# Start-up of the trunk: first weight unit loaded and split in four parts, parameter loads moved to the ScalarE queue, opening transposes and first norm interleaved with the parts

A Trainium2 kernel in raw Bass, reviewed for correctness before it was run.

## The reference

~~~python
import jax, jax.numpy as jnp
from jax import lax
import numpy as np
D_MODEL = 1024
BATCH = 1
SEQ = 256
DEPTH = 2
CHUNK = 64
EPS = 1e-6
HG_HEADS = 4
HG_DK = 128
HG_DV = 128
HG_WIDTH = HG_HEADS * HG_DV
SW_HEADS = 8
KV_HEADS = 2
GROUP = SW_HEADS // KV_HEADS
HEAD_DIM = 64
SW_WIDTH = SW_HEADS * HEAD_DIM
KV_WIDTH = KV_HEADS * HEAD_DIM
WINDOW = 128
W_CHUNKS = WINDOW // CHUNK
IN_WIDTH = 4 * HG_WIDTH + SW_WIDTH + 2 * KV_WIDTH + 2 * D_MODEL
D_FF = 3584
N_EXPERTS = 8
TOP_K = 2
N_DENSE = (DEPTH + 1) // 2
N_MOE = DEPTH // 2
PLE_DIM = 256
kernel_name = "hybrid_hgrn2_swa_moe_trunk"
def rms_norm(x, gain):
    xf = x.astype(jnp.float32)
    y = xf * lax.rsqrt(jnp.mean(xf * xf, axis=-1, keepdims=True) + EPS)
    return (y * gain.astype(jnp.float32)).astype(x.dtype)
def swiglu(h, wg, wu, wd):
    return (jax.nn.silu(h @ wg) * (h @ wu)) @ wd
def hgrn2_mixer(q, f_logit, inp, g, lb, norm_gain):
    B, S, _ = q.shape
    nc = S // CHUNK
    f = lb + (1.0 - lb) * jax.nn.sigmoid(f_logit.astype(jnp.float32))
    logf = jnp.log(f)
    k = 1.0 - f
    qf = jax.nn.silu(q.astype(jnp.float32))
    def to_chunks(t, d):
        return t.reshape(B, nc, CHUNK, HG_HEADS, d).transpose(1, 0, 3, 2, 4)
    tri = jnp.tril(jnp.ones((CHUNK, CHUNK), dtype=bool))
    def step(state, xs):
        qc, kc, ic, lfc = xs
        b = jnp.cumsum(lfc, axis=2)
        b_last = b[:, :, -1:, :]
        o_inter = jnp.einsum('bhtk,bhkv->bhtv', qc * jnp.exp(b), state)
        diff = b[:, :, :, None, :] - b[:, :, None, :, :]
        decay = jnp.exp(jnp.where(tri[:, :, None], diff, -jnp.inf))
        scores = jnp.einsum('bhtk,bhsk,bhtsk->bhts', qc, kc, decay)
        o_intra = jnp.einsum('bhts,bhsv->bhtv', scores, ic)
        new_state = (jnp.exp(b_last[:, :, 0, :])[..., None] * state
                     + jnp.einsum('bhsk,bhsv->bhkv', kc * jnp.exp(b_last - b), ic))
        return new_state, o_inter + o_intra
    init = jnp.zeros((B, HG_HEADS, HG_DK, HG_DV), jnp.float32)
    _, o = lax.scan(step, init, (to_chunks(qf, HG_DK), to_chunks(k, HG_DK),
                                 to_chunks(inp.astype(jnp.float32), HG_DV),
                                 to_chunks(logf, HG_DK)))
    o = o.transpose(1, 0, 3, 2, 4).reshape(B, S, HG_HEADS, HG_DV)
    o = rms_norm(o, norm_gain.reshape(HG_HEADS, HG_DV)).reshape(B, S, HG_WIDTH)
    return (o * jax.nn.silu(g.astype(jnp.float32))).astype(q.dtype)
def swa_mixer(q, k, v, q_gain, k_gain, sinks):
    B, S, _ = q.shape
    nc = S // CHUNK
    scale = HEAD_DIM ** -0.5
    q = rms_norm(q.reshape(B, S, SW_HEADS, HEAD_DIM), q_gain).astype(jnp.float32) * scale
    k = rms_norm(k.reshape(B, S, KV_HEADS, HEAD_DIM), k_gain).astype(jnp.float32)
    v = v.reshape(B, S, KV_HEADS, HEAD_DIM).astype(jnp.float32)
    pad = (W_CHUNKS - 1) * CHUNK
    def band(t):
        tp = jnp.pad(t, ((0, 0), (pad, 0), (0, 0), (0, 0)))
        tp = tp.reshape(B, nc + W_CHUNKS - 1, CHUNK, KV_HEADS, HEAD_DIM)
        return jnp.concatenate([tp[:, j:j + nc] for j in range(W_CHUNKS)], axis=2)
    qb = q.reshape(B, nc, CHUNK, KV_HEADS, GROUP, HEAD_DIM)
    kb, vb = band(k), band(v)
    s = jnp.einsum('bnqhgd,bnkhd->bnhgqk', qb, kb)
    key_chunk = (jnp.arange(nc)[:, None]
                 + (jnp.arange(W_CHUNKS * CHUNK) // CHUNK)[None, :] - (W_CHUNKS - 1))
    valid = key_chunk >= 0
    s = jnp.where(valid[None, :, None, None, None, :], s, -jnp.inf)
    sink = jnp.broadcast_to(
        sinks.astype(jnp.float32).reshape(KV_HEADS, GROUP)[None, None, :, :, None, None],
        s.shape[:-1] + (1,))
    probs = jax.nn.softmax(jnp.concatenate([s, sink], axis=-1), axis=-1)[..., :-1]
    o = jnp.einsum('bnhgqk,bnkhd->bnqhgd', probs, vb)
    return o.reshape(B, S, SW_WIDTH).astype(q.dtype)
def moe_swiglu(h, w_router, wg, wu, wd):
    B, S, D = h.shape
    t = h.reshape(B * S, D)
    logits = (t @ w_router).astype(jnp.float32)
    top_vals, top_idx = lax.top_k(logits, TOP_K)
    w = jax.nn.softmax(top_vals, axis=-1)
    gates = jnp.sum(jax.nn.one_hot(top_idx, N_EXPERTS, dtype=jnp.float32) * w[..., None], axis=1)
    def expert(acc, xs):
        g_e, wg_e, wu_e, wd_e = xs
        return acc + g_e[:, None].astype(t.dtype) * swiglu(t, wg_e, wu_e, wd_e), None
    acc, _ = lax.scan(expert, jnp.zeros_like(t), (gates.T, wg, wu, wd))
    return acc.reshape(B, S, D)
def setup_inputs(seed: int = 0) -> dict:
    key = jax.random.key(seed)
    ks = jax.random.split(key, 24)
    f32 = jnp.float32
    def nrm(k, shape, fan_in):
        return jax.random.normal(k, shape, f32) * fan_in ** -0.5
    def gain(k, shape):
        return 1.0 + 0.02 * jax.random.normal(k, shape, f32)
    return {
        "x": jax.random.normal(ks[0], (BATCH, SEQ, D_MODEL), f32),
        "p": jax.random.normal(ks[1], (DEPTH, BATCH, SEQ, PLE_DIM), f32),
        "lb_logits": jax.random.normal(ks[2], (DEPTH, HG_WIDTH), f32),
        "g_mix": gain(ks[3], (DEPTH, D_MODEL)),
        "w_in": nrm(ks[4], (DEPTH, D_MODEL, IN_WIDTH), D_MODEL),
        "q_norm": gain(ks[5], (DEPTH, HEAD_DIM)),
        "k_norm": gain(ks[6], (DEPTH, HEAD_DIM)),
        "sinks": 0.5 * jax.random.normal(ks[7], (DEPTH, SW_HEADS), f32),
        "hgrn_norm": gain(ks[8], (DEPTH, HG_WIDTH)),
        "w_pa": nrm(ks[9], (DEPTH, HG_WIDTH, D_MODEL), HG_WIDTH),
        "w_pb": nrm(ks[10], (DEPTH, SW_WIDTH, D_MODEL), SW_WIDTH),
        "w_o": nrm(ks[11], (DEPTH, D_MODEL, D_MODEL), D_MODEL),
        "g_ffn": gain(ks[12], (DEPTH, D_MODEL)),
        "w_dense_gate": nrm(ks[13], (N_DENSE, D_MODEL, D_FF), D_MODEL),
        "w_dense_up": nrm(ks[14], (N_DENSE, D_MODEL, D_FF), D_MODEL),
        "w_dense_down": nrm(ks[15], (N_DENSE, D_FF, D_MODEL), D_FF),
        "w_router": nrm(ks[16], (N_MOE, D_MODEL, N_EXPERTS), D_MODEL),
        "w_moe_gate": nrm(ks[17], (N_MOE, N_EXPERTS, D_MODEL, D_FF), D_MODEL),
        "w_moe_up": nrm(ks[18], (N_MOE, N_EXPERTS, D_MODEL, D_FF), D_MODEL),
        "w_moe_down": nrm(ks[19], (N_MOE, N_EXPERTS, D_FF, D_MODEL), D_FF),
        "g_ple": gain(ks[20], (DEPTH, D_MODEL)),
        "w_ple_gate": nrm(ks[21], (DEPTH, D_MODEL, D_MODEL), D_MODEL),
        "w_ple_up": nrm(ks[22], (DEPTH, PLE_DIM, D_MODEL), PLE_DIM),
    }
def reference(x, p, lb_logits, g_mix, w_in, q_norm, k_norm, sinks, hgrn_norm,
              w_pa, w_pb, w_o, g_ffn, w_dense_gate, w_dense_up, w_dense_down,
              w_router, w_moe_gate, w_moe_up, w_moe_down, g_ple, w_ple_gate, w_ple_up):
    lb_soft = jax.nn.softmax(lb_logits.astype(jnp.float32), axis=0)
    lb_all = jnp.cumsum(lb_soft, axis=0) - lb_soft[0]
    sizes = [HG_WIDTH] * 4 + [SW_WIDTH, KV_WIDTH, KV_WIDTH, D_MODEL, D_MODEL]
    split_points = np.cumsum(sizes)[:-1].tolist()
    for i in range(DEPTH):
        h = rms_norm(x, g_mix[i])
        proj = h @ w_in[i]
        qa, fa, ia, ga, qb, kb, vb, gate_a, gate_b = jnp.split(proj, split_points, axis=-1)
        ya = hgrn2_mixer(qa, fa, ia, ga, lb_all[i], hgrn_norm[i])
        yb = swa_mixer(qb, kb, vb, q_norm[i], k_norm[i], sinks[i])
        merged = (jax.nn.sigmoid(gate_a) * (ya @ w_pa[i])
                  + jax.nn.sigmoid(gate_b) * (yb @ w_pb[i]))
        x = x + merged @ w_o[i]
        h2 = rms_norm(x, g_ffn[i])
        if i % 2 == 0:
            j = i // 2
            x = x + swiglu(h2, w_dense_gate[j], w_dense_up[j], w_dense_down[j])
        else:
            j = i // 2
            x = x + moe_swiglu(h2, w_router[j], w_moe_gate[j], w_moe_up[j], w_moe_down[j])
        gate_p = jax.nn.sigmoid(rms_norm(x, g_ple[i]) @ w_ple_gate[i])
        x = x + gate_p * (p[i].astype(x.dtype) @ w_ple_up[i])
    return x
_drawn_inputs = setup_inputs
def setup_inputs(seed=0):
    import zlib
    import numpy as np
    out = dict(_drawn_inputs(seed))
    spreads = {}
    factors = {'q_norm': 6.389, 'k_norm': 3.697, 'sinks': 8.0, 'g_ple': 8.0}
    for name, (base, spread) in spreads.items():
        noise = np.random.default_rng([zlib.crc32(name.encode()), seed]).standard_normal(out[name].shape)
        drawn = base * np.exp(spread * noise) if base else spread * noise
        out[name] = __import__('jax').numpy.asarray(drawn.astype(out[name].dtype))
    for name, factor in factors.items():
        out[name] = (out[name] * factor).astype(out[name].dtype)
    return out
~~~

## The kernel before

This version passed the check below.

Parts that the change does not touch are left out, as marked.

~~~python
from contextlib import ExitStack
import concourse.bass as bass
from concourse import mybir
ALU = mybir.AluOpType
ACT = mybir.ActivationFunctionType
F32 = mybir.dt.float32
F32R = mybir.dt.float32r
I32 = mybir.dt.int32
U8 = mybir.dt.uint8
AX_X = mybir.AxisListType.X
P = 128
BANK = 512
EPS = 1e-6
CHUNK = 64
HEADS = 4
SW_HEADS = 8
KV_HEADS = 2
HEAD_DIM = 64
TOP_K = 2
RAW_SLOTS = 6
SLOTS = 3
UNIT = 2048
MASKED = -1e30
F_LEAST = 1e-19
def build_trunk(nc, x_in, p_in, lb_logits, g_mix, w_in, q_norm, k_norm, sinks, hgrn_norm, w_pa, w_pb, w_o,
                g_ffn, w_dense_gate, w_dense_up, w_dense_down, w_router, w_moe_gate, w_moe_up, w_moe_down,
                g_ple, w_ple_gate, w_ple_up, out):
    _, SEQ, D = x_in.shape
    DEPTH = p_in.shape[0]
    PLE = p_in.shape[3]
    IN = w_in.shape[2]
    D_FF = w_dense_gate.shape[2]
    EXPERTS = w_moe_gate.shape[1]
    TILES = SEQ // P
    KD = D // P
    HW = HEADS * P
    SW = SW_HEADS * HEAD_DIM
    KV = KV_HEADS * HEAD_DIM
    STEPS = D_FF // BANK
    EXTRA = 3
    ITEMS = EXPERTS + EXTRA + 1
# ... lines 42 to 46 left out
    F, Q, G, QA, KVA, I, GATES = range(7)
    IN_COLUMNS = [(HW, BANK), (0, BANK), (3 * HW, BANK), (4 * HW, BANK), (4 * HW + SW, 2 * KV), (2 * HW, BANK)]
    COLUMN_BANK = [4, 2, 0, 2, 0, 2, 0, 0, 0, 0]
    IN_COLUMNS += [(4 * HW + SW + 2 * KV + c * BANK, BANK) for c in range(2 * D // BANK)]
    OUTS = len(IN_COLUMNS) * TILES
    PER_STEP = 2 * KD * BANK // UNIT + BANK // P * D // UNIT
    G_UNITS = KD * BANK // UNIT
    D_UNITS = BANK // P * D // UNIT
    PER_ITEM = STEPS * PER_STEP
# ... lines 56 to 65 left out
    MIX_UNITS = [in_units(i) + wide_units(w_pa[i]) + wide_units(w_pb[i]) + wide_units(w_o[i]) for i in range(DEPTH)]
    PLE_UNITS = [wide_units(w_ple_gate[i]) + wide_units(w_ple_up[i]) for i in range(DEPTH)]
    IN_UNITS = len(in_units(0))
    COLUMN_UNIT = [sum(KD * width // UNIT for _, width in IN_COLUMNS[:c]) for c in range(len(IN_COLUMNS) + 1)]
    GATE_UNITS = D * D // P // UNIT
    PA_AT, PB_AT = IN_UNITS, IN_UNITS + 2
    WO_AT = IN_UNITS + 4
# ... lines 73 to 75 left out
    def down_units(w, step):
        kt = BANK // P
        return [rows(w, step * kt + k0, UNIT // D) for k0 in range(0, kt, UNIT // D)]
    def mixer_units(gate, up, down):
        units = []
        for s in range(STEPS):
            units += column_units(gate, s) + column_units(up, s)
            if s:
                units += down_units(down, s - 1)
        return units + down_units(down, STEPS - 1)
    DENSE_UNITS = mixer_units(w_dense_gate[0], w_dense_up[0], w_dense_down[0])
    MIX0 = 0
    DENSE0 = len(MIX_UNITS[0])
    PLE0 = DENSE0 + len(DENSE_UNITS)
    MIX1 = PLE0 + len(PLE_UNITS[0])
    UP1 = MIX1 + len(MIX_UNITS[1])
    MOE = UP1 + 1
    MIX_AT = [MIX0, MIX1]
    END = MOE + GATE_UNITS
    LEVEL_HALF = [64, 32, 16, 8, 4, 2, 1, 128]
    LEVEL_COUNT = len(LEVEL_HALF)
    TASKS = [(0, 0, 8), (1, 0, 4), (1, 4, 4)]
    OUT_PRODUCTS = 5
    P_BANK = [4, 7]
    OUT_BANK = [2, 2, 6]
    NORM_BANK = [0, 0, 4]
    def item_gate(s):
        return 0 if s == 0 else 2 * G_UNITS + (s - 1) * PER_STEP
    def item_up(s):
        return item_gate(s) + G_UNITS
    def item_down(s):
        return item_up(s + 1) + G_UNITS if s + 1 < STEPS else PER_ITEM - D_UNITS
    with ExitStack() as ctx:
        def sb(name, shape, dt=F32):
            return ctx.enter_context(nc.sbuf_tensor(name, shape, dt))
        def sem(name):
            return ctx.enter_context(nc.semaphore(name))
        raw = sb("raw", [P, RAW_SLOTS, UNIT])
        w_hi = sb("w_hi", [P, SLOTS, UNIT], F32R)
        w_lo = sb("w_lo", [P, SLOTS, UNIT], F32R)
        x = sb("x", [P, TILES, D])
        normed = sb("normed", [P, TILES, D])
        hT = [sb("hT_hi", [P, KD, SEQ], F32R), sb("hT_lo", [P, KD, SEQ], F32R)]
# ... lines 119 to 153 left out
        LEVELS = [64, 32, 16, 8, 4, 2, 1]
# ... lines 155 to 185 left out
        chosen = sb("chosen", [P, TILES, EXPERTS])
        gate_w = sb("gate_w", [P, TILES, EXPERTS])
        top = sb("top", [P, TILES])
        place = sb("place", [P, TILES, EXPERTS])
        over = sb("over", [P, EXPERTS])
        over_before = sb("over_before", [P, EXPERTS])
        extra_of = sb("extra_of", [P, EXTRA, EXPERTS])
        item_place = sb("item_place", [P, TILES, ITEMS])
        item_gate_w = sb("item_gate_w", [P, TILES, ITEMS])
        item_expert = sb("item_expert", [P, ITEMS])
        item_expert_i = sb("item_expert_i", [P, ITEMS], I32)
        n_items = sb("n_items", [P, 1])
        n_items_i = sb("n_items_i", [P, 1], I32)
        ps = ctx.enter_context(nc.psum_tensor("ps", [P, 8, BANK], F32))
        GATE, UP, TRA, TRB = 4, 5, 6, 7
        def banks(b, n=1):
            return ps[:, b:b + n, :].rearrange("p b n -> p (b n)")
        x_loaded = sem("x_loaded")
        params_loaded = sem("params_loaded")
        p_loaded = sem("p_loaded")
        raw_filled = [sem(f"raw{s}_filled") for s in range(RAW_SLOTS)]
        high_ready = sem("high_ready")
        low_ready = sem("low_ready")
        units_used = sem("units_used")
        pool_constants = sem("pool_constants")
        vector_constants = sem("vector_constants")
        params_transposed = sem("params_transposed")
        params_ready = sem("params_ready")
        lb_exps = sem("lb_exps")
        lb_diffs = sem("lb_diffs")
        vector_step = sem("vector_step")
        pool_step = sem("pool_step")
        squares_ready = sem("squares_ready")
        rstd_ready = sem("rstd_ready")
        normed_ready = sem("normed_ready")
        x_transposed = sem("x_transposed")
        router_loaded = sem("router_loaded")
        router_high = sem("router_high")
        pb_tile0 = sem("pb_tile0")
        out_tile0 = sem("out_tile0")
        pick_gates_ready = sem("pick_gates_ready")
        hT_high = sem("hT_high")
        hT_ready = sem("hT_ready")
# ... lines 229 to 298 left out
        ple_up_tile0 = sem("ple_up_tile0")
        ple_up_taken = sem("ple_up_taken")
        stored = sem("stored")
        MIX_GAIN, FFN_GAIN, PLE_GAIN = 0, DEPTH * KD, 2 * DEPTH * KD
        HGRN_GAIN = 3 * DEPTH * KD
        LB_AT = HGRN_GAIN + DEPTH * HEADS
        Q_GAIN = LB_AT + DEPTH * HEADS
        K_GAIN = Q_GAIN + DEPTH
        PARAM_ROWS = K_GAIN + DEPTH
        PARAM_DMAS = 3 + 2 + 4
        block = ctx.enter_context(nc.Block())
        @block.sync
        def _(sp):
            for t in range(TILES):
                sp.dma_start(x[:, t, :], x_in[0, t * P:(t + 1) * P, :]).then_inc(x_loaded, 16)
            def load_unit(n, source, items=0):
                if n >= RAW_SLOTS:
                    sp.wait_ge(low_ready, n - RAW_SLOTS + 1 + items * PER_ITEM)
                k = source.shape[1]
                dst = raw[:, n % RAW_SLOTS, :].rearrange("p (k n) -> p k n", k=k)
                sp.dma_start(dst, source).then_inc(raw_filled[n % RAW_SLOTS], 16)
            load_unit(0, MIX_UNITS[0][0])
            for base, w in ((MIX_GAIN, g_mix), (FFN_GAIN, g_ffn), (PLE_GAIN, g_ple)):
                sp.dma_start(param_rows[base:base + DEPTH * KD, :],
                             w.rearrange("l (k p) -> (l k) p", p=P)).then_inc(params_loaded, 16)
            for base, w in ((HGRN_GAIN, hgrn_norm), (LB_AT, lb_logits)):
                sp.dma_start(param_rows[base:base + DEPTH * HEADS, :],
                             w.rearrange("l (h p) -> (l h) p", p=P)).then_inc(params_loaded, 16)
            for base, w in ((Q_GAIN, q_norm), (K_GAIN, k_norm)):
                for half in range(2):
                    sp.dma_start(param_rows[base:base + DEPTH, half * HEAD_DIM:(half + 1) * HEAD_DIM],
                                 w).then_inc(params_loaded, 16)
            load_unit(1, MIX_UNITS[0][1])
            sp.dma_start(router[:, :, :], w_router[0].rearrange("(k p) e -> p k e", p=P)).then_inc(router_loaded, 16)
            sp.dma_start(sink_row[:, :, :], sinks.unsqueeze(0).to_broadcast([P, DEPTH, SW_HEADS])).then_inc(router_loaded, 16)
            def load_p(layer):
                sp.dma_start(p_tok[:, :, :], p_in[layer, 0].rearrange("(t p) d -> p t d", p=P)).then_inc(p_loaded, 16)
            load_p(0)
            for n, source in list(enumerate(MIX_UNITS[0] + DENSE_UNITS + PLE_UNITS[0]))[2:]:
                load_unit(n, source)
            sp.wait_ge(p_transposed, 1)
            load_p(1)
            for n, source in enumerate(MIX_UNITS[1] + PLE_UNITS[1][GATE_UNITS:]):
                load_unit(MIX1 + n, source)
            for n, source in enumerate(mixer_units(w_moe_gate[0, 0], w_moe_up[0, 0], w_moe_down[0, 0])):
                load_unit(MOE + n, source)
            sp.wait_ge(routed, 1)
            count = sp.value_load(n_items_i[0:1, 0:1], min_val=EXPERTS, max_val=EXPERTS + EXTRA)
            with sp.Fori(1, count) as t:
                e = sp.value_load(item_expert_i[0:1, bass.ds(t, 1)], min_val=0, max_val=EXPERTS - 1)
                def expert(w):
                    return w[0, bass.ds(e, 1), :, :].rearrange("e k n -> (e k) n")
                for n, source in enumerate(mixer_units(expert(w_moe_gate), expert(w_moe_up), expert(w_moe_down))):
# ... lines 352 to 354 left out
            for t in range(TILES):
                sp.wait_ge(x_updated, TILES * 4 + t + 1)
                sp.dma_start(out[0, t * P:(t + 1) * P, :], x[:, t, :]).then_inc(stored, 16)
            sp.wait_ge(stored, 16 * TILES)
        @block.gpsimd
        def _(pool):
# ... lines 361 to 372 left out
            def norm_rstd(n):
                pool.wait_ge(squares_ready, TILES * (n + 1))
                link(nc.gpsimd.tensor_scalar(meansq[:, :], sumsq[:, :], 1.0 / D, EPS, ALU.mult, ALU.add))
                nc.gpsimd.tensor_tensor(rstd[:, :], meansq[:, :], minus_half[:, 0:TILES], ALU.pow).then_inc(rstd_ready, 1)
# ... lines 377 to 389 left out
        def _(act_e):
            split = [0]
            def keep_up(used, items=0, end=None):
                while split[0] < (used + SLOTS if end is None else min(used + SLOTS, end)):
                    n = split[0]
                    act_e.wait_ge(raw_filled[n % RAW_SLOTS], 16 * (n // RAW_SLOTS + 1) + items * (16 * PER_ITEM // RAW_SLOTS))
                    if n >= SLOTS:
                        act_e.wait_ge(units_used, n - SLOTS + 1 + items * PER_ITEM)
                    nc.scalar.activation(w_hi[:, n % SLOTS, :], raw[:, n % RAW_SLOTS, :], ACT.Copy).then_inc(high_ready, 1)
                    split[0] += 1
            def take_p(layer):
                act_e.wait_ge(p_transposed, layer + 1)
                nc.scalar.activation(inner[0][:, 0:PLE * TILES], banks(P_BANK[layer]), ACT.Copy).then_inc(pT_high, 1)
            def norm(n, gain, used, items=0):
                for k in range(KD):
                    if k % 2 == 0:
                        act_e.wait_ge(x_transposed, 4 * n + k // 2 + 1)
                    nc.scalar.activation(hT[0][:, k, :], banks(NORM_BANK[n % 3] + k // 2)[:, k % 2 * SEQ:(k % 2 + 1) * SEQ],
                                         ACT.Copy, scale=params[:, gain + k:gain + k + 1]).then_inc(hT_high, 1)
                if n == 4:
                    take_p(1)
                else:
                    keep_up(used, items, END if n == 5 else None)
                for t in range(TILES):
                    nc.scalar.activation(normed[:, t, :], x[:, t, :], ACT.Square,
                                         accum_out=sumsq[:, t:t + 1]).then_inc(squares_ready, 1)
                keep_up(used, items, END if n == 5 else None)
            def mixer(layer):
                base = MIX_AT[layer]
                tasks = len(TASKS) * layer
                def take(c, dst, func, of_heads=False):
# ... lines 421 to 423 left out
                    for t in range(TILES):
                        src = banks(COLUMN_BANK[c] + t)[:, 0:IN_COLUMNS[c][1]]
                        if of_heads:
                            src = src.rearrange("p (g h d) -> p g h d", g=KV_HEADS, d=HEAD_DIM)
                        nc.scalar.activation(dst(t), src, func, scale=rstd[:, t:t + 1]).then_inc(proj_taken, 1)
                def take_gates(c):
                    take(c, lambda t: branch[:, t, (c - GATES) * BANK:(c - GATES + 1) * BANK], ACT.Copy)
# ... lines 431 to 443 left out
                def take_probs(a):
                    act_e.wait_ge(sw_probs_transposed, tasks + a + 1)
                    nc.scalar.activation(sw_pT, banks(2, 2), ACT.Copy).then_inc(sw_pT_ready, 1)
                act_e.wait_ge(rstd_ready, 3 * layer + 1)
                take(F, lambda t: f_tok[:, t, :], ACT.Sigmoid)
# ... lines 449 to 456 left out
                act_e.wait_ge(proj_taken, layer * OUTS + TILES * (KVA + 1))
                nc.scalar.activation(sw_sq[:, :, :], qkv[:, :, 0:SW + KV], ACT.Square).then_inc(sw_squares, 1)
                level_exp(2)
                keep_up(base + 9)
# ... lines 461 to 474 left out
                act_e.wait_ge(hgrn_out, TILES * (layer + 1))
                nc.scalar.activation(level_tile[0], banks(TRA, 2), ACT.Square).then_inc(hgrn_squares, 1)
                take_probs(1)
                take_gates(GATES + 2)
# ... lines 479 to 482 left out
                for h in range(HEADS):
                    nc.scalar.activation(innerT[0][:, h, :], banks(GATE, 2)[:, h * SEQ:(h + 1) * SEQ], ACT.Copy,
                                         scale=params[:, g0 + h:g0 + h + 1]).then_inc(yaT_high, 1)
                take_probs(2)
                take_gates(GATES + 3)
                keep_up(base + 19)
                for h in range(2):
                    act_e.wait_ge(yb_transposed, 2 * layer + h + 1)
                    nc.scalar.activation(hT[0][:, 2 * h:2 * h + 2, :], banks(GATE + h).rearrange("p (h t) -> p h t", h=2),
                                         ACT.Copy).then_inc(ybT_high, 1)
                nc.scalar.activation(branch[:, :, 0:D], branch[:, :, 0:D], ACT.Sigmoid).then_inc(branch_ready, 1)
                keep_up(base + PB_AT)
                nc.scalar.activation(branch[:, :, D:2 * D], branch[:, :, D:2 * D], ACT.Sigmoid).then_inc(branch_ready, 1)
                keep_up(base + WO_AT - 1)
                for g in range(4):
                    act_e.wait_ge(merged_transposed, 4 * layer + g + 1)
                    nc.scalar.activation(hT[0][:, 2 * g:2 * g + 2, :], banks(g).rearrange("p (k t) -> p k t", k=2),
                                         ACT.Copy).then_inc(mergedT_high, 1)
                keep_up(base + WO_AT + GATE_UNITS - 1)
            def dense():
                act_e.wait_ge(rstd_ready, 2)
                for s in range(STEPS):
                    keep_up(DENSE0 + item_gate(s) + G_UNITS - 1)
                    act_e.wait_ge(units_used, DENSE0 + item_gate(s) + G_UNITS)
                    for t in range(TILES):
                        nc.scalar.activation(act[t], banks(4 + t), ACT.Silu, scale=rstd[:, t:t + 1]).then_inc(silu_done, 1)
                    keep_up(DENSE0 + (item_down(s - 1) + D_UNITS if s else item_up(s) + G_UNITS) - 1)
                    for t in range(TILES):
                        act_e.wait_ge(act_transposed, TILES * s + t + 1)
                        nc.scalar.activation(innerT[0][:, :, t * P:(t + 1) * P], banks(6 + t).rearrange("p (k t) -> p k t", k=4),
                                             ACT.Copy).then_inc(actT_high, 1)
                keep_up(PLE0 - 1)
            def take_ple_up(t):
                if t == 0:
                    act_e.wait_ge(ple_up_tile0, 1)
                else:
                    act_e.wait_ge(units_used, UP1 + 1)
                nc.scalar.activation(ple_up[:, t, :], banks(2 * t, 2), ACT.Copy).then_inc(ple_up_taken, 1)
            def experts():
                act_e.wait_ge(rstd_ready, 5)
                for t in range(TILES):
                    nc.scalar.activation(normed[:, t, :], x[:, t, :], ACT.Copy, scale=rstd[:, t:t + 1]).then_inc(normed_ready, 1)
                act_e.wait_ge(top_ready, 1)
                nc.scalar.activation(gate_w[:, :, :], gate_w[:, :, :], ACT.Exp).then_inc(route_exps, 1)
                for t in range(TILES):
                    take_ple_up(t)
                def gathered_high(count):
                    for k in range(KD):
                        if k % 4 == 0:
                            act_e.wait_ge(gathered, count * 2 + (k // 4 - 1))
                        nc.scalar.activation(hT[0][:, k, 0:P], banks(GATE, 2)[:, k * P:(k + 1) * P], ACT.Copy,
                                             scale=params[:, FFN_GAIN + KD + k:FFN_GAIN + KD + k + 1]).then_inc(gatheredT_high, 1)
                gathered_high(1)
                keep_up(MOE)
                act_e.wait_ge(routed, 1)
                count = act_e.value_load(n_items_i[0:1, 0:1], min_val=EXPERTS, max_val=EXPERTS + EXTRA)
                with act_e.Fori(0, count) as t:
                    def actT_high_part(s):
                        act_e.wait_ge(item_act_transposed, t * STEPS + s + 1)
                        nc.scalar.activation(innerT[0][:, :, 0:P], banks(TRA).rearrange("p (k t) -> p k t", k=4),
                                             ACT.Copy).then_inc(item_actT_high, 1)
                    for s in range(STEPS):
                        keep_up(MOE + item_gate(s) + G_UNITS, t)
# ... lines 546 to 554 left out
                    for half in range(2):
# ... lines 556 to 558 left out
                            act_e.wait_ge(units_used, t * PER_ITEM + MOE + PER_ITEM)
                        nc.scalar.activation(y_item[:, half * BANK:(half + 1) * BANK], banks(half),
                                             ACT.Copy).then_inc(item_y_taken, 1)
                    keep_up(MOE + PER_ITEM, t)
                split[0] -= PER_ITEM
                return count
            def embedding(layer, items=0):
                base, end = (PLE0, None) if layer == 0 else (MOE, END)
                norm(3 * layer + 2, PLE_GAIN + layer * KD, base, items)
                if layer == 0:
                    take_p(0)
                nc.scalar.activation(lb_tmp[:, 0, :], ones[:, 0:HEADS], ACT.Sigmoid)
                keep_up(base + GATE_UNITS - 1, items, end)
                act_e.wait_ge(rstd_ready, 3 * layer + 3)
                for t in range(TILES):
                    if layer and t == 0:
                        act_e.wait_ge(out_tile0, OUT_PRODUCTS)
                    else:
                        act_e.wait_ge(units_used, base + GATE_UNITS + items * PER_ITEM)
                    nc.scalar.activation(ple_gate[:, t, :], banks(2 * t, 2), ACT.Sigmoid,
                                         scale=rstd[:, t:t + 1]).then_inc(ple_gate_ready, 1)
            act_e.wait_ge(pool_constants, 1)
            nc.scalar.activation(lb_tmp[:, 0, :], ones[:, 0:HEADS], ACT.Copy)
            keep_up(MIX0 + 1 - SLOTS)
            act_e.wait_ge(params_ready, 1)
            norm(0, MIX_GAIN, MIX0)
            act_e.wait_ge(router_loaded, 32)
            nc.scalar.activation(router_parts[:, :, 0, :], router[:, :, :], ACT.Copy).then_inc(router_high, 1)
            keep_up(MIX0 + 1)
            act_e.wait_ge(lb_diffs, 1)
            nc.scalar.activation(lb_tmp[:, 1:3, :], lb_tmp[:, 1:3, :], ACT.Exp).then_inc(lb_exps, 1)
            mixer(0)
            norm(1, FFN_GAIN, DENSE0)
            dense()
            embedding(0)
            norm(3, MIX_GAIN + KD, MIX1)
            mixer(1)
            norm(4, FFN_GAIN + KD, UP1)
            embedding(1, experts())
        @block.vector
        def _(dve):
            steps = [0]
            def link(ins):
                steps[0] += 1
                ins.then_inc(vector_step, 1)
                dve.wait_ge(vector_step, steps[0])
            split = [0]
            def keep_up(used, items=0, end=None):
                while split[0] < (used + SLOTS if end is None else min(used + SLOTS, end)):
                    n = split[0]
                    dve.wait_ge(high_ready, n + 1 + items * PER_ITEM)
                    nc.vector.tensor_tensor(w_lo[:, n % SLOTS, :], raw[:, n % RAW_SLOTS, :],
                                            w_hi[:, n % SLOTS, :].bitcast(F32), ALU.subtract).then_inc(low_ready, 1)
                    split[0] += 1
            def low(part, full, cols):
                return nc.vector.tensor_tensor(part[1][cols], full, part[0][cols].bitcast(F32), ALU.subtract)
            def first_constants():
                dve.wait_ge(pool_constants, 1)
                nc.vector.tensor_tensor(ident[:, :], int_a, int_b, ALU.is_equal).then_inc(vector_constants, 1)
                dve.wait_ge(params_transposed, 1)
                nc.vector.memset(sw_mask[:, :], 0.0)
                nc.vector.tensor_copy(params[:, 0:PARAM_ROWS], banks(TRB)[:, 0:PARAM_ROWS]).then_inc(params_ready, 1)
                dve.wait_ge(params_ready, 1)
            def constants():
# ... lines 623 to 641 left out
                nc.vector.tensor_tensor(lb_tmp[:, 1, :], l0, lb_tmp[:, 0, :], ALU.subtract)
                nc.vector.tensor_tensor(lb_tmp[:, 2, :], l1, lb_tmp[:, 0, :], ALU.subtract).then_inc(lb_diffs, 1)
                dve.wait_ge(lb_exps, 1)
                link(nc.vector.tensor_tensor(lb_tmp[:, 3, :], lb_tmp[:, 1, :], lb_tmp[:, 2, :], ALU.add))
# ... lines 646 to 651 left out
                link(nc.vector.tensor_scalar(lb_rest[:, :, :], lb[:, :, :], -1.0, 1.0, ALU.mult, ALU.add))
            def norm_low(n, gain):
                for k in range(KD):
                    dve.wait_ge(hT_high, KD * n + k // 2 * 2 + 2)
                    last = nc.vector.scalar_tensor_tensor(hT[1][:, k, :],
                                                          banks(NORM_BANK[n % 3] + k // 2)[:, k % 2 * SEQ:(k % 2 + 1) * SEQ],
                                                          params[:, gain + k:gain + k + 1], hT[0][:, k, :].bitcast(F32),
                                                          ALU.mult, ALU.subtract)
                    if k % 2:
                        last.then_inc(hT_ready, 1)
            def exponents(j):
                half = LEVEL_HALF[j]
# ... lines 664 to 711 left out
            def softmax_max(layer, a):
# ... lines 713 to 722 left out
                nc.vector.tensor_scalar(sw_negmax[:, hs], sw_max[:, hs], -1.0, None, ALU.mult)
                nc.vector.tensor_tensor(sw_sink[:, hs], sink, sw_max[:, hs], ALU.subtract).then_inc(sw_max_ready, 1)
            def attention_norm(layer, a):
                t, h0, heads = TASKS[a]
# ... lines 727 to 736 left out
            def mixer(layer):
# ... lines 738 to 840 left out
                for g in range(4):
                    dve.wait_ge(mergedT_high, 4 * layer + g + 1)
                    low(hT, banks(g).rearrange("p (k t) -> p k t", k=2),
                        (slice(None), slice(2 * g, 2 * g + 2))).then_inc(mergedT_ready, 1)
                keep_up(base + WO_AT + GATE_UNITS - 1)
                add_to_x(4, 3 * layer + 1, base + WO_AT + GATE_UNITS)
# ... lines 847 to 851 left out
            def dense():
                dve.wait_ge(rstd_ready, 2)
                for s in range(STEPS):
# ... lines 855 to 861 left out
                    for t in range(TILES):
                        dve.wait_ge(actT_high, TILES * s + t + 1)
                        low(innerT, banks(6 + t).rearrange("p (k t) -> p k t", k=4),
                            (slice(None), slice(None), slice(t * P, (t + 1) * P))).then_inc(actT_ready, 1)
                keep_up(PLE0 - 1)
                add_to_x(0, 2, PLE0)
            def route():
# ... lines 869 to 881 left out
                nc.vector.tensor_tensor(gate_w[:, :, :], logits[:, :, :], top[:, :].unsqueeze(2).to_broadcast([P, TILES, EXPERTS]),
                                        ALU.subtract).then_inc(top_ready, 1)
                nc.vector.tensor_tensor(pair_a[:, :, :, :], other, own, ALU.is_gt)
                link(nc.vector.tensor_tensor(pair_b[:, :, :, :], other, own, ALU.is_equal))
# ... lines 886 to 948 left out
            def experts():
# ... lines 950 to 954 left out
                with dve.Fori(0, count) as t:
                    def actT_low_part(s):
                        dve.wait_ge(item_actT_high, t * STEPS + s + 1)
                        low(innerT, banks(TRA).rearrange("p (k t) -> p k t", k=4),
                            (slice(None), slice(None), slice(0, P))).then_inc(item_actT, 1)
                    for s in range(STEPS):
                        keep_up(MOE + item_gate(s) + G_UNITS, t)
                        if s == 0:
                            dve.wait_ge(pick_transposed, t + 1)
                            nc.vector.tensor_copy(spread, banks(TRB)[:, 0:SEQ]).then_inc(spread_ready, 1)
                        else:
                            actT_low_part(s - 1)
# ... lines 967 to 984 left out
                split[0] -= PER_ITEM
                return count
            def split_p(layer):
                dve.wait_ge(pT_high, layer + 1)
                low(inner, banks(P_BANK[layer]), (slice(None), slice(0, PLE * TILES))).then_inc(pT_ready, 1)
            def embedding(layer, items=0):
                base, end = (PLE0, None) if layer == 0 else (MOE, END)
                norm_low(3 * layer + 2, PLE_GAIN + layer * KD)
                keep_up(base, items, end)
                if layer == 0:
                    split_p(0)
                keep_up(base + GATE_UNITS - 1, items, end)
                for t in range(TILES):
                    if layer == 0 and t == 0:
                        dve.wait_ge(out_tile0, 3)
                    elif layer == 0:
                        dve.wait_ge(units_used, base + GATE_UNITS + 1)
                    dve.wait_ge(ple_gate_ready, TILES * layer + t + 1)
                    up = ple_up[:, t, :] if layer else banks(4 + 2 * t, 2)
                    link(nc.vector.tensor_tensor(ple_gate[:, t, :], ple_gate[:, t, :], up, ALU.mult))
                    nc.vector.tensor_tensor(x[:, t, :], x[:, t, :], ple_gate[:, t, :], ALU.add).then_inc(x_updated, 1)
            first_constants()
            keep_up(MIX0 + 1 - SLOTS)
            norm_low(0, MIX_GAIN)
            keep_up(MIX0)
            constants()
            mixer(0)
            norm_low(1, FFN_GAIN)
            keep_up(DENSE0)
            dense()
            embedding(0)
            norm_low(3, MIX_GAIN + KD)
            keep_up(MIX1)
            mixer(1)
            norm_low(4, FFN_GAIN + KD)
            split_p(1)
            keep_up(UP1)
            embedding(1, experts())
        @block.tensor
        def _(pe):
            def products(o, x_parts, x_cols, n, width, k, cols, first, last, items=0):
                parts = [a[:, n % SLOTS, :].rearrange("p (k n) -> p k n", n=width)[:, k, cols] for a in (w_hi, w_lo)]
                if k == 0:
                    pe.wait_ge(low_ready, n + 1 + items * PER_ITEM)
                nc.tensor.matmul(o, x_parts[0][x_cols], parts[0], start=first, stop=False)
                nc.tensor.matmul(o, x_parts[0][x_cols], parts[1], start=False, stop=False)
                return nc.tensor.matmul(o, x_parts[1][x_cols], parts[0], start=False, stop=last)
            def mm(o, lhsT, rhs, start, stop):
                return nc.tensor.matmul(o, lhsT, rhs, start=start, stop=stop)
            def transpose_tokens(src, bank, done, ready, ready_at, ready_step=1):
                for t in range(TILES):
                    pe.wait_ge(ready, ready_at + (t + 1) * ready_step)
                    for k in range(KD):
                        last = nc.tensor.transpose(banks(bank + k // 2)[:, k % 2 * SEQ + t * P:k % 2 * SEQ + (t + 1) * P],
                                                   src[:, t, k * P:(k + 1) * P], ident[:, :])
                        if t and k % 2:
                            last.then_inc(done, 1)
            def columns(k, t):
                return (slice(None), k, slice(t * P, (t + 1) * P))
            def flip_p(layer):
                pe.wait_ge(p_loaded, 16 * (layer + 1))
                for k in range(PLE // P):
                    for t in range(TILES):
                        last = nc.tensor.transpose(banks(P_BANK[layer])[:, k * SEQ + t * P:k * SEQ + (t + 1) * P],
# ... lines 1049 to 1051 left out
            def wide_unit(base, u, n_units, x_parts, bank0, items=0, ready=None, ready_at=0, tile0_done=None):
# ... lines 1053 to 1064 left out
                last.then_inc(units_used, 1)
            def column_unit(n0, u, width, bank0, norm=None):
                per = UNIT // width
                for k in range(u * per, (u + 1) * per):
                    if norm is not None and k % 2 == 0:
                        pe.wait_ge(hT_ready, 4 * norm + k // 2 + 1)
                    for t in range(TILES):
                        last = products(banks(bank0 + t)[:, 0:width], hT, columns(k, t), n0 + u, width, k % per,
# ... lines 1073 to 1260 left out
            def route():
                flip_p(1)
                for k in range(KD):
                    if k % 2 == 0:
                        pe.wait_ge(hT_ready, 16 + k // 2 + 1)
                    for t in range(TILES):
                        mm(banks(GATE + t)[:, 0:2 * EXPERTS], hT[0][columns(k, t)], router_parts[:, k, :, :], k == 0, False)
# ... lines 1268 to 1286 left out
            def experts():
# ... lines 1288 to 1294 left out
                with pe.Fori(0, count) as t:
                    def step_product(first_unit, bank, first=False):
                        for k in range(KD):
                            if first and k % 4 == 0:
# ... lines 1299 to 1346 left out
                    pe.wait_ge(spread_ready, t + 1)
                    for half in range(2):
                        pe.wait_ge(item_y_taken, t * 2 + half + 1)
                        for n in range(TILES):
                            last = mm(banks((2 if n == 0 else TRA) + half), spread[:, n * P:(n + 1) * P],
                                      y_item[:, half * BANK:(half + 1) * BANK], True, True)
                        last.then_inc(item_combined, 1)
                return count
            def embedding(layer, count=0):
                n = 3 * layer + 2
                base = PLE0 if layer == 0 else MOE
                for u in range(GATE_UNITS):
                    wide_unit(base, u, GATE_UNITS, hT, 0, count, ready=hT_ready, ready_at=4 * n,
                              tile0_done=out_tile0 if layer and u == GATE_UNITS - 1 else None)
                    if layer == 0 and u == 0:
                        pe.wait_ge(hT_ready, 4 * n + 4)
                        flip_p(layer)
                if layer == 0:
                    pe.wait_ge(pT_ready, 1)
                    wide_unit(base + GATE_UNITS, 0, 1, pT, 4, tile0_done=out_tile0)
            pe.wait_ge(vector_constants, 1)
            pe.wait_ge(params_loaded, 16 * PARAM_DMAS)
            nc.tensor.transpose(banks(TRB)[:, 0:PARAM_ROWS], param_rows[0:PARAM_ROWS, :],
                                ident[0:PARAM_ROWS, 0:PARAM_ROWS]).then_inc(params_transposed, 1)
            transpose_tokens(x, 0, x_transposed, x_loaded, 0, 16)
            mixer(0)
            transpose_tokens(x, 0, x_transposed, x_updated, 0)
            dense()
            transpose_tokens(x, 4, x_transposed, x_updated, 2)
            embedding(0)
            pe.wait_ge(ple_gate_ready, TILES)
            transpose_tokens(x, 0, x_transposed, x_updated, 4)
            mixer(1)
            transpose_tokens(x, 0, x_transposed, x_updated, 6)
            count = experts()
            for k in range(KD):
                if k % 4 == 0:
                    pe.wait_ge(item_added[k // 4], count + k // 4)
                if k == 0:
                    pe.wait_ge(gatheredT_ready, count * 2 + 2)
                for t in range(TILES):
                    last = nc.tensor.transpose(banks(4 + k // 2)[:, k % 2 * SEQ + t * P:k % 2 * SEQ + (t + 1) * P],
                                               x[:, t, k * P:(k + 1) * P], ident[:, :])
                if k % 2:
                    last.then_inc(x_transposed, 1)
            embedding(1, count)
_INS = ["x", "p", "lb_logits", "g_mix", "w_in", "q_norm", "k_norm", "sinks", "hgrn_norm", "w_pa", "w_pb", "w_o",
        "g_ffn", "w_dense_gate", "w_dense_up", "w_dense_down", "w_router", "w_moe_gate", "w_moe_up", "w_moe_down",
        "g_ple", "w_ple_gate", "w_ple_up"]
def kernel(**inputs):
# ... lines 1397 to 1402 left out
    for name in _INS:
        a = _np.ascontiguousarray(inputs[name])
        arrays[f"in_{name}"] = a
        args.append(nc.dram_tensor(f"in_{name}", a.shape, _mybir.dt.from_np(a.dtype), kind="ExternalInput").ap())
    shape = inputs["x"].shape
    args.append(nc.dram_tensor("trunk_out", shape, _mybir.dt.float32, kind="ExternalOutput").ap())
# ... lines 1409 to 1412 left out
~~~

## The change

The change shortens the time to the first matmul. Weight unit 0 arrives as four 512-column DMAs. ScalarE and VectorE split each part into high and low halves between the steps of the first norm, and TensorE waits part by part. The nine parameter loads go out on the ScalarE DMA queue, so the SP queue carries only x and weights at the start, and the first tile of x is transposed before the parameters are needed.

~~~diff
--- before.py
+++ after.py
@@ -93,8 +93,9 @@
     MIX_AT = [MIX0, MIX1]
     END = MOE + GATE_UNITS
     LEVEL_HALF = [64, 32, 16, 8, 4, 2, 1, 128]
     LEVEL_COUNT = len(LEVEL_HALF)
+    FIRST_PARTS = UNIT // BANK
     TASKS = [(0, 0, 8), (1, 0, 4), (1, 4, 4)]
     OUT_PRODUCTS = 5
     P_BANK = [4, 7]
     OUT_BANK = [2, 2, 6]
@@ -203,8 +204,11 @@
         x_loaded = sem("x_loaded")
         params_loaded = sem("params_loaded")
         p_loaded = sem("p_loaded")
         raw_filled = [sem(f"raw{s}_filled") for s in range(RAW_SLOTS)]
+        first_filled = [sem(f"first{k}_filled") for k in range(FIRST_PARTS - 1)]
+        first_high = sem("first_high")
+        first_low = sem("first_low")
         high_ready = sem("high_ready")
         low_ready = sem("low_ready")
         units_used = sem("units_used")
         pool_constants = sem("pool_constants")
@@ -316,19 +320,11 @@
                     sp.wait_ge(low_ready, n - RAW_SLOTS + 1 + items * PER_ITEM)
                 k = source.shape[1]
                 dst = raw[:, n % RAW_SLOTS, :].rearrange("p (k n) -> p k n", k=k)
                 sp.dma_start(dst, source).then_inc(raw_filled[n % RAW_SLOTS], 16)
-            load_unit(0, MIX_UNITS[0][0])
-            for base, w in ((MIX_GAIN, g_mix), (FFN_GAIN, g_ffn), (PLE_GAIN, g_ple)):
-                sp.dma_start(param_rows[base:base + DEPTH * KD, :],
-                             w.rearrange("l (k p) -> (l k) p", p=P)).then_inc(params_loaded, 16)
-            for base, w in ((HGRN_GAIN, hgrn_norm), (LB_AT, lb_logits)):
-                sp.dma_start(param_rows[base:base + DEPTH * HEADS, :],
-                             w.rearrange("l (h p) -> (l h) p", p=P)).then_inc(params_loaded, 16)
-            for base, w in ((Q_GAIN, q_norm), (K_GAIN, k_norm)):
-                for half in range(2):
-                    sp.dma_start(param_rows[base:base + DEPTH, half * HEAD_DIM:(half + 1) * HEAD_DIM],
-                                 w).then_inc(params_loaded, 16)
+            for k in range(FIRST_PARTS):
+                sp.dma_start(raw[:, 0, k * BANK:(k + 1) * BANK], MIX_UNITS[0][0][:, k, :]).then_inc(
+                    raw_filled[0] if k == FIRST_PARTS - 1 else first_filled[k], 16)
             load_unit(1, MIX_UNITS[0][1])
             sp.dma_start(router[:, :, :], w_router[0].rearrange("(k p) e -> p k e", p=P)).then_inc(router_loaded, 16)
             sp.dma_start(sink_row[:, :, :], sinks.unsqueeze(0).to_broadcast([P, DEPTH, SW_HEADS])).then_inc(router_loaded, 16)
             def load_p(layer):
@@ -576,13 +572,42 @@
                     else:
                         act_e.wait_ge(units_used, base + GATE_UNITS + items * PER_ITEM)
                     nc.scalar.activation(ple_gate[:, t, :], banks(2 * t, 2), ACT.Sigmoid,
                                          scale=rstd[:, t:t + 1]).then_inc(ple_gate_ready, 1)
+            def load_params():
+                for base, w in ((MIX_GAIN, g_mix), (FFN_GAIN, g_ffn), (PLE_GAIN, g_ple)):
+                    act_e.dma_start(param_rows[base:base + DEPTH * KD, :],
+                                    w.rearrange("l (k p) -> (l k) p", p=P)).then_inc(params_loaded, 16)
+                for base, w in ((HGRN_GAIN, hgrn_norm), (LB_AT, lb_logits)):
+                    act_e.dma_start(param_rows[base:base + DEPTH * HEADS, :],
+                                    w.rearrange("l (h p) -> (l h) p", p=P)).then_inc(params_loaded, 16)
+                for base, w in ((Q_GAIN, q_norm), (K_GAIN, k_norm)):
+                    for half in range(2):
+                        act_e.dma_start(param_rows[base:base + DEPTH, half * HEAD_DIM:(half + 1) * HEAD_DIM],
+                                        w).then_inc(params_loaded, 16)
+            def first_high_part(k):
+                act_e.wait_ge(raw_filled[0] if k == FIRST_PARTS - 1 else first_filled[k], 16)
+                cols = slice(k * BANK, (k + 1) * BANK)
+                nc.scalar.activation(w_hi[:, 0, cols], raw[:, 0, cols], ACT.Copy).then_inc(
+                    high_ready if k == FIRST_PARTS - 1 else first_high, 1)
+            load_params()
             act_e.wait_ge(pool_constants, 1)
             nc.scalar.activation(lb_tmp[:, 0, :], ones[:, 0:HEADS], ACT.Copy)
-            keep_up(MIX0 + 1 - SLOTS)
+            first_high_part(0)
             act_e.wait_ge(params_ready, 1)
-            norm(0, MIX_GAIN, MIX0)
+            for k in range(KD):
+                if k % 2 == 0:
+                    act_e.wait_ge(x_transposed, k // 2 + 1)
+                nc.scalar.activation(hT[0][:, k, :], banks(NORM_BANK[0] + k // 2)[:, k % 2 * SEQ:(k % 2 + 1) * SEQ],
+                                     ACT.Copy, scale=params[:, MIX_GAIN + k:MIX_GAIN + k + 1]).then_inc(hT_high, 1)
+                if k % 2 and k // 2 + 1 < FIRST_PARTS:
+                    first_high_part(k // 2 + 1)
+            split[0] = 1
+            keep_up(MIX0)
+            for t in range(TILES):
+                nc.scalar.activation(normed[:, t, :], x[:, t, :], ACT.Square,
+                                     accum_out=sumsq[:, t:t + 1]).then_inc(squares_ready, 1)
+            keep_up(MIX0)
             act_e.wait_ge(router_loaded, 32)
             nc.scalar.activation(router_parts[:, :, 0, :], router[:, :, :], ACT.Copy).then_inc(router_high, 1)
             keep_up(MIX0 + 1)
             act_e.wait_ge(lb_diffs, 1)
@@ -1002,11 +1027,29 @@
                     dve.wait_ge(ple_gate_ready, TILES * layer + t + 1)
                     up = ple_up[:, t, :] if layer else banks(4 + 2 * t, 2)
                     link(nc.vector.tensor_tensor(ple_gate[:, t, :], ple_gate[:, t, :], up, ALU.mult))
                     nc.vector.tensor_tensor(x[:, t, :], x[:, t, :], ple_gate[:, t, :], ALU.add).then_inc(x_updated, 1)
+            def first_low_part(k):
+                if k == FIRST_PARTS - 1:
+                    dve.wait_ge(high_ready, 1)
+                else:
+                    dve.wait_ge(first_high, k + 1)
+                cols = slice(k * BANK, (k + 1) * BANK)
+                nc.vector.tensor_tensor(w_lo[:, 0, cols], raw[:, 0, cols], w_hi[:, 0, cols].bitcast(F32),
+                                        ALU.subtract).then_inc(low_ready if k == FIRST_PARTS - 1 else first_low, 1)
             first_constants()
-            keep_up(MIX0 + 1 - SLOTS)
-            norm_low(0, MIX_GAIN)
+            first_low_part(0)
+            for k in range(KD):
+                dve.wait_ge(hT_high, k + 1)
+                last = nc.vector.scalar_tensor_tensor(hT[1][:, k, :],
+                                                      banks(NORM_BANK[0] + k // 2)[:, k % 2 * SEQ:(k % 2 + 1) * SEQ],
+                                                      params[:, MIX_GAIN + k:MIX_GAIN + k + 1], hT[0][:, k, :].bitcast(F32),
+                                                      ALU.mult, ALU.subtract)
+                if k % 2:
+                    last.then_inc(hT_ready, 1)
+                    if k // 2 + 1 < FIRST_PARTS:
+                        first_low_part(k // 2 + 1)
+            split[0] = 1
             keep_up(MIX0)
             constants()
             mixer(0)
             norm_low(1, FFN_GAIN)
@@ -1023,9 +1066,11 @@
         @block.tensor
         def _(pe):
             def products(o, x_parts, x_cols, n, width, k, cols, first, last, items=0):
                 parts = [a[:, n % SLOTS, :].rearrange("p (k n) -> p k n", n=width)[:, k, cols] for a in (w_hi, w_lo)]
-                if k == 0:
+                if n == 0 and k < FIRST_PARTS - 1:
+                    pe.wait_ge(first_low, k + 1)
+                elif k == 0 or n == 0:
                     pe.wait_ge(low_ready, n + 1 + items * PER_ITEM)
                 nc.tensor.matmul(o, x_parts[0][x_cols], parts[0], start=first, stop=False)
                 nc.tensor.matmul(o, x_parts[0][x_cols], parts[1], start=False, stop=False)
                 return nc.tensor.matmul(o, x_parts[1][x_cols], parts[0], start=False, stop=last)
@@ -1364,12 +1409,19 @@
                 if layer == 0:
                     pe.wait_ge(pT_ready, 1)
                     wide_unit(base + GATE_UNITS, 0, 1, pT, 4, tile0_done=out_tile0)
             pe.wait_ge(vector_constants, 1)
-            pe.wait_ge(params_loaded, 16 * PARAM_DMAS)
-            nc.tensor.transpose(banks(TRB)[:, 0:PARAM_ROWS], param_rows[0:PARAM_ROWS, :],
-                                ident[0:PARAM_ROWS, 0:PARAM_ROWS]).then_inc(params_transposed, 1)
-            transpose_tokens(x, 0, x_transposed, x_loaded, 0, 16)
+            for t in range(TILES):
+                pe.wait_ge(x_loaded, (t + 1) * 16)
+                for k in range(KD):
+                    last = nc.tensor.transpose(banks(k // 2)[:, k % 2 * SEQ + t * P:k % 2 * SEQ + (t + 1) * P],
+                                               x[:, t, k * P:(k + 1) * P], ident[:, :])
+                    if t and k % 2:
+                        last.then_inc(x_transposed, 1)
+                if t == 0:
+                    pe.wait_ge(params_loaded, 16 * PARAM_DMAS)
+                    nc.tensor.transpose(banks(TRB)[:, 0:PARAM_ROWS], param_rows[0:PARAM_ROWS, :],
+                                        ident[0:PARAM_ROWS, 0:PARAM_ROWS]).then_inc(params_transposed, 1)
             mixer(0)
             transpose_tokens(x, 0, x_transposed, x_updated, 0)
             dense()
             transpose_tokens(x, 4, x_transposed, x_updated, 2)
~~~

## The check

The check is the build for the chip, then a run in the instruction-level simulator with its race detector on. The run must end, and the outputs must be finite and agree with the reference within bounds. The ways it can end:

A. it passes
B. a data race: two accesses to the same memory (SBUF, PSUM or DRAM) that nothing orders, a PSUM bank conflict among them
C. a semaphore race: a wait that different increments can meet, or an increment or clear that is not ordered with a wait and can change what the wait sees
D. deadlock or hang: instructions wait on each other for ever, whether the build finds the cycle, the simulator stops, or the run times out
E. NaN or inf turns up in an output or on the way
F. wrong values: finite, but they differ from the reference by more than the check allows
G. a read of memory that was never written or still holds another tile's data, or an access out of bounds
H. the build refuses the kernel: no space, an operand or instruction that the hardware rules do not allow, or a check of the builder such as low-precision accumulation
I. the chip stops the program with an error

## The review, before the run

**PSUM banks 0–3, first norm (least trusted).** TensorE leaves the transposed x in `banks(NORM_BANK[0] + k // 2)`, 256 columns per k. Columns k=0 and k=1 therefore share bank 0, k=2 and k=3 share bank 1, and so on. ScalarE reads each half with an ACT.Copy and increments `hT_high` once per k. VectorE then reads the same half with `scalar_tensor_tensor`.

The shared helper `norm_low` waits with `dve.wait_ge(hT_high, KD * n + k // 2 * 2 + 2)`. That holds VectorE until ScalarE has finished both halves of the bank. The new inline loop waits with `dve.wait_ge(hT_high, k + 1)`.

For k=0 the wait is met at `hT_high` = 1. ScalarE then goes straight to k=1, because `first_high_part` comes only after odd k. So ScalarE reads bank 0, columns 256–511, while VectorE reads bank 0, columns 0–255, on the same 128 partitions.

Nothing orders these two reads. `x_transposed` is already at 1, and ScalarE waits for nothing from VectorE here. The same happens at k=2, 4 and 6. The ScalarE read covers 256 elements per partition, a few hundred nanoseconds, so the overlap is real in time too.

The bytes are disjoint and both accesses are reads, so values in an ideal memory would be right. The Trainium skill's PSUM page, however, counts two engines on one bank and quadrant as a collision, reads against reads and disjoint columns included. The rounded-up wait in `norm_low` does not protect data; k+1 would suffice for that. It only makes sense as a bank guard, and the new loop lacks it. The one doubt is whether the detector reports read against read.

**Unit 0 in `raw`.** FIRST_PARTS = 2048 // 512 = 4. Parts 0–2 have their own semaphores, and part 3 adds 16 to `raw_filled[0]`. Unit 6 waits for 32 on that semaphore, as before. SP refills slot 0 after `low_ready` ≥ 1, which comes from VectorE's part 3, behind its earlier parts and behind ScalarE's. Safe.

**High and low parts.** `first_high` and `first_low` get three increments each. Part 3 gives `high_ready` and `low_ready` their first. Both engines do part 0 first, then parts 1, 2, 3 after k = 1, 3, 5. `split[0] = 1` followed by `keep_up(MIX0)` handles units 1 and 2, so later counts are unchanged. Safe.

**TensorE `products`.** n == 0 occurs only for the first unit. k % per runs 0–3 and waits `first_low` 1, 2, 3, then `low_ready` 1. Each wait reaches back through VectorE to ScalarE's write of the same columns. Safe.

**Parameters.** 3 + 2 + 4 = 9 DMAs, and the wait is for 144, all of them. Issue from ScalarE is allowed and needs no earlier event. The transpose goes to bank 7, away from banks 0–3. Safe.

**`x_loaded`.** TensorE now waits for 16 while the second x DMA may still be in flight on the same semaphore. Formerly the parameter wait came first. The two DMAs share the SP queue and the 16/32 thresholds are old, so a report is possible but less likely.

**x transposes.** Four `x_transposed` increments come from t=1, odd k, as before. ScalarE reads a bank only once both tiles are in it. Safe.

**Deadlock.** ScalarE issues the parameter DMAs first. TensorE transposes x tile 0 and then the parameters, and VectorE copies them. ScalarE waits `params_ready` after part 0, which needs only a DMA. VectorE's part 0 needs only `first_high` 1. No cycle.

**Numerics, shapes, memory.** Each DMA and slice is [128, 512], and the four parts cover the unit. The arithmetic is the same subtraction, cut into pieces. Nothing is read before it is written. Five more semaphores are a small addition.

A 0.18, B 0.70, C 0.06, D 0.02, E 0.005, F 0.01, G 0.005, H 0.015, I 0.005

Forecast: B.

## The result

The version failed with a semaphore race.

~~~text
SemaphoreRace: PE (I-3020) waits for semaphore $100 x_loaded >= 16, which can be met by SP (I-52) (incremented it to 16) and also by SP (I-53) (incremented it to 32): on hardware the wait may pass after either.
~~~

## The repair

A later version passed the same check. Against the failing version:

~~~diff
--- before.py
+++ after.py
@@ -195,19 +195,19 @@
         item_gate_w = sb("item_gate_w", [P, TILES, ITEMS])
         item_expert = sb("item_expert", [P, ITEMS])
         item_expert_i = sb("item_expert_i", [P, ITEMS], I32)
         n_items = sb("n_items", [P, 1])
         n_items_i = sb("n_items_i", [P, 1], I32)
         ps = ctx.enter_context(nc.psum_tensor("ps", [P, 8, BANK], F32))
         GATE, UP, TRA, TRB = 4, 5, 6, 7
         def banks(b, n=1):
             return ps[:, b:b + n, :].rearrange("p b n -> p (b n)")
-        x_loaded = sem("x_loaded")
+        x_loaded = [sem(f"x{t}_loaded") for t in range(TILES)]
         params_loaded = sem("params_loaded")
         p_loaded = sem("p_loaded")
         raw_filled = [sem(f"raw{s}_filled") for s in range(RAW_SLOTS)]
         first_filled = [sem(f"first{k}_filled") for k in range(FIRST_PARTS - 1)]
         first_high = sem("first_high")
         first_low = sem("first_low")
         high_ready = sem("high_ready")
         low_ready = sem("low_ready")
         units_used = sem("units_used")
@@ -308,19 +308,19 @@
         LB_AT = HGRN_GAIN + DEPTH * HEADS
         Q_GAIN = LB_AT + DEPTH * HEADS
         K_GAIN = Q_GAIN + DEPTH
         PARAM_ROWS = K_GAIN + DEPTH
         PARAM_DMAS = 3 + 2 + 4
         block = ctx.enter_context(nc.Block())
         @block.sync
         def _(sp):
             for t in range(TILES):
-                sp.dma_start(x[:, t, :], x_in[0, t * P:(t + 1) * P, :]).then_inc(x_loaded, 16)
+                sp.dma_start(x[:, t, :], x_in[0, t * P:(t + 1) * P, :]).then_inc(x_loaded[t], 16)
             def load_unit(n, source, items=0):
                 if n >= RAW_SLOTS:
                     sp.wait_ge(low_ready, n - RAW_SLOTS + 1 + items * PER_ITEM)
                 k = source.shape[1]
                 dst = raw[:, n % RAW_SLOTS, :].rearrange("p (k n) -> p k n", k=k)
                 sp.dma_start(dst, source).then_inc(raw_filled[n % RAW_SLOTS], 16)
             for k in range(FIRST_PARTS):
                 sp.dma_start(raw[:, 0, k * BANK:(k + 1) * BANK], MIX_UNITS[0][0][:, k, :]).then_inc(
                     raw_filled[0] if k == FIRST_PARTS - 1 else first_filled[k], 16)
@@ -1033,19 +1033,19 @@
                     dve.wait_ge(high_ready, 1)
                 else:
                     dve.wait_ge(first_high, k + 1)
                 cols = slice(k * BANK, (k + 1) * BANK)
                 nc.vector.tensor_tensor(w_lo[:, 0, cols], raw[:, 0, cols], w_hi[:, 0, cols].bitcast(F32),
                                         ALU.subtract).then_inc(low_ready if k == FIRST_PARTS - 1 else first_low, 1)
             first_constants()
             first_low_part(0)
             for k in range(KD):
-                dve.wait_ge(hT_high, k + 1)
+                dve.wait_ge(hT_high, k // 2 * 2 + 2)
                 last = nc.vector.scalar_tensor_tensor(hT[1][:, k, :],
                                                       banks(NORM_BANK[0] + k // 2)[:, k % 2 * SEQ:(k % 2 + 1) * SEQ],
                                                       params[:, MIX_GAIN + k:MIX_GAIN + k + 1], hT[0][:, k, :].bitcast(F32),
                                                       ALU.mult, ALU.subtract)
                 if k % 2:
                     last.then_inc(hT_ready, 1)
                     if k // 2 + 1 < FIRST_PARTS:
                         first_low_part(k // 2 + 1)
             split[0] = 1
@@ -1405,19 +1405,19 @@
                               tile0_done=out_tile0 if layer and u == GATE_UNITS - 1 else None)
                     if layer == 0 and u == 0:
                         pe.wait_ge(hT_ready, 4 * n + 4)
                         flip_p(layer)
                 if layer == 0:
                     pe.wait_ge(pT_ready, 1)
                     wide_unit(base + GATE_UNITS, 0, 1, pT, 4, tile0_done=out_tile0)
             pe.wait_ge(vector_constants, 1)
             for t in range(TILES):
-                pe.wait_ge(x_loaded, (t + 1) * 16)
+                pe.wait_ge(x_loaded[t], 16)
                 for k in range(KD):
                     last = nc.tensor.transpose(banks(k // 2)[:, k % 2 * SEQ + t * P:k % 2 * SEQ + (t + 1) * P],
                                                x[:, t, k * P:(k + 1) * P], ident[:, :])
                     if t and k % 2:
                         last.then_inc(x_transposed, 1)
                 if t == 0:
                     pe.wait_ge(params_loaded, 16 * PARAM_DMAS)
                     nc.tensor.transpose(banks(TRB)[:, 0:PARAM_ROWS], param_rows[0:PARAM_ROWS, :],
                                         ident[0:PARAM_ROWS, 0:PARAM_ROWS]).then_inc(params_transposed, 1)
~~~

## Which parts matter

Each of these was run through the same check:

- only the part of the repair at lines 1042 to 1042 (from `dve.wait_ge(hT_high, k + 1)`) of the failing version: failed with a semaphore race, as before
- the repair without its part at lines 1042 to 1042 (from `dve.wait_ge(hT_high, k + 1)`) of the failing version: failed with a data race ("PsumBankConflict: PSUM bank conflict (core 0): DVE READ(ps) and the earlier Activation READ(ps) both use PSUM bank 0, partitions 0-31, and nothing orders them: the earlier instruction is Activation instruction #13 and engine DVE is only synchronized with Activation instructions through #12. Two engines may not access one 2048-byte PSUM bank within the same 32-partition quadrant at the same time, reads included and whether or not their bytes overlap (here partitions 0-127 on Activation and 0-127 on DVE): the bank is one single-ported RAM per partition and")

## Why

**The fault.** SP issues both x tiles back to back, with no wait between them, and both add to one semaphore: `sp.dma_start(x[:, t, :], x_in[0, t * P:(t + 1) * P, :]).then_inc(x_loaded, 16)`. The two increments bring it to 16 and to 32.

TensorE's new opening loop waits `pe.wait_ge(x_loaded, (t + 1) * 16)`, which is 16 for t=0. At that point TensorE has waited only for `vector_constants`, which has nothing to do with either x load. The wait for 16 can therefore pass on the first increment or on the second. That is the message: `PE (I-3020)` waits for `x_loaded >= 16`, met by `SP (I-52)` at 16 "and also by SP (I-53)" at 32. The t=1 wait for 32 is the full total and is not ambiguous.

**Why the earlier version passed.** Both 16 and 32 were waited for there too, through `transpose_tokens(x, 0, x_transposed, x_loaded, 0, 16)`. That call came after `pe.wait_ge(params_loaded, 16 * PARAM_DMAS)`, and SP issued the parameter DMAs behind the two x DMAs. By the time TensorE reached the wait for 16, it already held evidence of later work on the same queue.

The change removed this twice. It moved the parameter DMAs to the ScalarE queue, and it put the first x wait ahead of the parameter wait. That the checker drew its order from queue position is an inference, and on a chip a shared queue does not make DMAs complete in order. No run undoes one of the two moves alone.

**What cures it.** Three places of the repair belong together: `x_loaded = [sem(f"x{t}_loaded") for t in range(TILES)]`, `.then_inc(x_loaded[t], 16)` and `pe.wait_ge(x_loaded[t], 16)`. Each semaphore now has one increment, and its wait is for all of it. Only tile t's own load can meet the wait, so this is a cure and does not merely silence the check.

**The other line.** `dve.wait_ge(hT_high, k // 2 * 2 + 2)` has nothing to do with the semaphore race. With that line alone repaired, the check failed "with a semaphore race, as before".

It removes a second fault. Columns k=0 and k=1 share a PSUM bank, and `hT_high` ≥ 1 let VectorE read one half while ScalarE read the other. The repair without this line failed with `PsumBankConflict`, `DVE READ(ps)` against `Activation READ(ps)` on bank 0. Rounding the wait up to the end of each pair holds VectorE off until ScalarE has left the bank.

Both parts are needed to pass. The semaphore race is reported first, and in the dependency chain the x wait precedes the transposes that fill those banks.

**Not settled.** The evidence does not show whether moving the parameter wait back in front of the x loop, with the loads still on ScalarE's queue, would satisfy the check (not run). The three `x_loaded` places were not run separately either.

## On a chip

Harm on a chip is possible: the Trainium skill's page "DMA: Bandwidth & Descriptors" says that two DMAs in flight on one semaphore can let the wait for the first pass early, because the second one's early engine completions fill the count, and that stale partitions were observed on trn2. TensorE would then transpose rows of x tile 0 that have not landed, giving wrong values with nothing in the code to notice. This rests on that page and the code; no chip run is shown.

## The review in hindsight

The review chose B for the PSUM bank conflict in the new norm loop. That fault is real: the run without its repair reported it. It was not the first to fail.

The step that went wrong is: "The two DMAs share the SP queue and the 16/32 thresholds are old, so a report is possible but less likely." It counted a shared queue as a sign that completions are ordered, and old thresholds as a sign of safety in a new place. The Trainium skill's DMA page denies the first: completion is not FIFO per issuing engine, and it asks for one semaphore per in-flight slot.

The second was contradicted one sentence earlier: "Formerly the parameter wait came first." The threshold was old, but the wait that stood in front of it now came after it, and the diff had moved the parameter loads off SP's queue as well. Listing what TensorE had waited for before `pe.wait_ge(x_loaded, (t + 1) * 16)` leaves only `vector_constants`. With two unwaited increments of 16 pending, a wait for 16 has two ways to be met.

Order also mattered. The x wait precedes the transposes that fill the banks of the norm loop, so with both faults in view the semaphore one was the likelier first report. The review gave C 0.06.

## What to carry to other kernels

When a wait is moved earlier, check again what it relied on from the waits it now precedes; when the DMAs that a wait covered move to another queue, check again every wait that relied on it. A partial threshold on a semaphore shared by several DMAs in flight is ambiguous, so give each load its own semaphore or wait for the full total. When a shared helper is copied inline, keep its odd-looking rounding: a wait stricter than the data needs may be keeping two engines off one PSUM bank. After finding one fault, look for another that the run would reach sooner.
